# A change to a kernel

A Trainium2 kernel in raw Bass. Each change is traced through the code before it is run; then its result is given, and at the end why.

## The inputs

From the reference program:

~~~python
D_MODEL = 1024
BATCH = 1
SEQ = 256
DEPTH = 1
MEM_LEN = 256
HEAD_DIM = 128
ATTN_HEADS = 6
ATTN_KV_HEADS = 2
ATTN_GROUP = ATTN_HEADS // ATTN_KV_HEADS
WINDOW = 128
BLOCK = 128
ROPE_DIM = HEAD_DIM // 4
ROPE_THETA = 500000.0
LRU_WIDTH = 768
LRU_BLOCKS = 6
LRU_BLOCK_W = LRU_WIDTH // LRU_BLOCKS
CONV_WIDTH = 4
CONV_LEFT = CONV_WIDTH // 2
LRU_C = 8.0
MEM_HEADS = 4
N_BRANCH = 3
PEER_HEADS = 8
PEER_KEYS = 128
PEER_EXPERTS = PEER_KEYS * PEER_KEYS
PEER_QDIM = 256
PEER_HALF = PEER_QDIM // 2
PEER_TOPK = 16
PEER_CHUNK = 128
EPS = 1e-6
NEG_INF = -1e30
ATTN_Q_W = ATTN_HEADS * HEAD_DIM
ATTN_KV_W = ATTN_KV_HEADS * HEAD_DIM
MEM_Q_W = MEM_HEADS * HEAD_DIM
GATE_W = N_BRANCH * D_MODEL
IN_W = ATTN_Q_W + 2 * ATTN_KV_W + 2 * LRU_WIDTH + MEM_Q_W + GATE_W
DEPTH_2 = 2
N_MIXERS = 2
D_FF = 4 * D_MODEL
RMS_EPS = 1e-6
NEG_INF_2 = -1e30
GDN_HEADS = D_MODEL // 128
GDN_DK = 128
GDN_DV = 128
GDN_CONV = 5
GDN_CHUNK = 64
GDN_QKV = GDN_HEADS * (2 * GDN_DK + GDN_DV)
def setup_inputs(seed=0):
    out = dict(first_inputs(seed))
    for name, value in second_inputs(seed + 1).items():
        if name != "x":
            out[name + "_2"] = value
    return out
def setup_inputs(seed=0):
    import zlib
    import numpy as np
    out = dict(_drawn_inputs(seed))
    spreads = {}
    factors = {'g_mix': 2.789,
     'g_mem': 7.456,
     'gate_b': 6.191,
     'attn_sink': 64.0,
     'lru_br': 8.0,
     'lru_bi': 6.516,
     'norm_mix_2': 3.122,
     'norm_final_2': 23.495,
     'rel_bias_2': 50.368,
     'gdn_norm_w_2': 16.45,
     'g_ffn': 8.0,
     'norm_mlp_2': 8.0,
     'dswa_w_in_2': 2.858,
     'dswa_w_out_2': 2.842}
    for name, (base, spread) in spreads.items():
        noise = np.random.default_rng([zlib.crc32(name.encode()), seed]).standard_normal(out[name].shape)
        drawn = base * np.exp(spread * noise) if base else spread * noise
        out[name] = __import__('jax').numpy.asarray(drawn.astype(out[name].dtype))
    for name, factor in factors.items():
        out[name] = (out[name] * factor).astype(out[name].dtype)
    return out
~~~

## The kernel

This version passes the check below. Parts that the changes do not touch are left out, as marked.

~~~python
from contextlib import ExitStack
import numpy as np
import concourse.bass as bass
from concourse import mybir
F32 = mybir.dt.float32
I32 = mybir.dt.int32
U32 = mybir.dt.uint32
F32R = mybir.dt.float32r
ALU = mybir.AluOpType
ACT = mybir.ActivationFunctionType
AX = mybir.AxisListType
P = 128
S = 256
TT = S // P
D = 1024
KC = D // P
# ... lines 17 to 21 left out
HEADS, KV_HEADS, MEM_HEADS = 6, 2, 4
GROUP = HEADS // KV_HEADS
SCALE = float(P) ** -0.5
LRU_B = 6
# ... lines 26 to 30 left out
DS_HEADS, DS_E, DS_PER = 18, 64, 6
DS_DIL = (1, 4, 16)
# ... lines 33 to 94 left out
    before = (i[:, None] <= i[None, :]).astype(np.float32)
# ... lines 96 to 114 left out
    def up(self, instruction):
        instruction.then_inc(self.sem, 1)
        self.n += 1
    def settle(self, eng):
        eng.wait_ge(self.sem, self.turn + self.n)
# ... lines 120 to 141 left out
    def take(self, *dims):
        v = carve(self.k, self.at, *dims)
        self.at += int(np.prod(dims))
        return v
# ... lines 146 to 201 left out
    for tt in range(TT):
# ... lines 203 to 213 left out
def split_lo(k, dve, u, turn=0):
    dve.wait_ge(k.hi_ready, turn + (u - k.whole_units + 1))
    dve.tensor_tensor(k.ring_lo[:, u % RING, :], k.ring[:, u % RING, :], plain(k.w_hi[:, u % 2, :]), ALU.subtract).then_inc(k.lo_ready, 1)
# ... lines 217 to 225 left out
    for tt in range(TT):
# ... lines 227 to 270 left out
class Seam:
    def __init__(self, k, gcol, banks):
# ... lines 273 to 278 left out
        self.sums, self.mean, self.inverse = (k.small[:, at + a:at + b] for a, b in ((0, 4), (4, 6), (6, 8)))
# ... lines 280 to 282 left out
    def turn(self, pe, j):
        pe.wait_ge(self.k.x_added, self.at + j + 1)
        for c in range(2):
            for tt in range(TT):
                last = pe.transpose(self.k.ps[self.banks[j]][:, c * S + tt * P:c * S + (tt + 1) * P],
                                    self.k.x[:, tt, (2 * j + c) * P:(2 * j + c + 1) * P], self.k.ident)
        last.then_inc(self.k.x_turned, 1)
    def round_hi(self, act, j):
        act.wait_ge(self.k.x_turned, self.at + j + 1)
        for c in range(2):
            n = 2 * j + c
            last = act.activation(self.hi[:, n, :], self.k.ps[self.banks[j]][:, c * S:(c + 1) * S], ACT.Copy,
                                  scale=self.gcol[:, n:n + 1])
# ... lines 296 to 307 left out
        for tt in range(TT):
# ... lines 309 to 345 left out
class QuerySeam(Seam):
    def __init__(self, k, gcol, banks):
# ... lines 348 to 350 left out
        self.sums, self.mean, self.inverse, self.roots = (
            k.small[:, a:b] for a, b in ((32, 40), (40, 42), (42, 44), (44, 46)))
# ... lines 353 to 355 left out
        for tt in range(TT):
# ... lines 357 to 359 left out
class DoubleSeam(Seam):
    def __init__(self, k, gcol, banks):
# ... lines 362 to 364 left out
        self.x_sums, self.w_sums, self.mean, self.inner, self.both, self.product = (
            k.small[:, 4 * n:4 * n + 4] for n in range(6))
        self.roots, self.spare = k.small[:, 24:28], k.small[:, 28:29]
# ... lines 368 to 379 left out
    def factors(self, dve, own):
# ... lines 381 to 388 left out
        own.up(dve.scalar_tensor_tensor(out=e, in0=self.w_sums[:, 0:2], scalar=1.0 / D, in1=e, op0=ALU.mult,
                                        op1=ALU.add))
# ... lines 391 to 393 left out
        own.up(dve.scalar_tensor_tensor(out=e, in0=self.w_sums[:, 2:4], scalar=1.0 / D, in1=e, op0=ALU.mult,
                                        op1=ALU.add))
# ... lines 396 to 398 left out
        for tt in range(TT):
            last = dve.tensor_scalar(self.one[:, tt, :], self.k.ident, self.roots[:, 2 + tt:3 + tt], None, ALU.mult)
        last.then_inc(self.one_ready, 1)
    def take_root(self, act):
        act.wait_ge(self.factor_ready, 1)
        act.activation(self.roots, self.both, ACT.Sqrt).then_inc(self.root_ready, 1)
    def normed(self, dve):
        for tt in range(TT):
# ... lines 407 to 419 left out
class LastNorm:
    def __init__(self, k):
        self.k = k
        self.w, self.g_rows, self.junk = carve(k, 26624, TT, D), carve(k, 28672, D), carve(k, 30720, TT, 2, D // 2)
        self.sums, self.mean, self.inverse, self.root = (k.small[:, a:a + 4] for a in (0, 4, 8, 12))
        self.scaled = ctx_sem(k, "last_scaled")
# ... lines 426 to 447 left out
    def take_root(self, act, tt):
        act.wait_ge(self.mean_ready, self.steps_at + tt + 1)
        act.activation(self.root[:, tt:tt + 1], self.inverse[:, tt:tt + 1], ACT.Sqrt).then_inc(self.root_ready, 1)
    def scale_left(self, dve, tt):
        dve.wait_ge(self.root_ready, self.steps_at + tt + 1)
        dve.tensor_scalar(self.k.x[:, tt, 0:512], self.w[:, tt, 0:512], self.root[:, tt:tt + 1], None,
                          ALU.mult).then_inc(self.scaled, 1)
    def scale_right(self, act, tt):
        act.wait_ge(self.root_ready, self.steps_at + tt + 1)
        act.activation(self.k.x[:, tt, 512:D], self.w[:, tt, 512:D], ACT.Copy,
                       scale=self.root[:, tt:tt + 1]).then_inc(self.scaled, 1)
    def store(self, sp):
        for tt in range(TT):
            sp.wait_ge(self.scaled, 2 * (tt + 1))
            sp.dma_start(self.k.out[tt * P:(tt + 1) * P, :], self.k.x[:, tt, :]).then_inc(self.k.x_saved, 16)
        sp.wait_ge(self.k.x_saved, 48)
def norm_roots(k, act, src, junk, st):
    for tt in range(TT):
        act.activation(junk[:, tt, :], src[:, tt, :], ACT.Square,
                       accum_out=st[:, tt:tt + 1]).then_inc(k.squares, 1)
    act.wait_ge(k.mean_ready, k.norms + 1)
    act.activation(st[:, 6:8], st[:, 4:6], ACT.Sqrt).then_inc(k.root_ready, 1)
# ... lines 470 to 500 left out
        own.up(dve.scalar_tensor_tensor(out=p, in0=p, scalar=1.0 / c, in1=t2, op0=ALU.add, op1=ALU.mult))
        own.settle(dve)
    own.up(dve.scalar_tensor_tensor(out=p, in0=p, scalar=1.0, in1=t, op0=ALU.add, op1=ALU.mult))
# ... lines 504 to 510 left out
def done_mark(k, pe, sem):
    pe.matmul(k.ps[7][0:1, 511:512], k.ident[:, 0:1], k.ident[:, 0:1], start=True, stop=True).then_inc(sem, 1)
def mixer_layout(k):
    lay = Layout(k, 0)
# ... lines 515 to 536 left out
def projections(k):
    m, ps, U = k.mix, k.ps, FIRST
    acc, rope_ps, turn_ps = [ps[0], ps[1]], ps[5], [ps[2], ps[3], ps[4], ps[6]]
    lay = Layout(k, m.free_f)
# ... lines 541 to 550 left out
    st = [k.small[:, 8 * n:8 * n + 8] for n in range(2)]
# ... lines 552 to 555 left out
    own = k.steps
# ... lines 557 to 569 left out
    with k.nc.Block() as block:
# ... lines 571 to 581 left out
        def _(pe):
# ... lines 583 to 588 left out
            def turn(n):
                if n == 0:
                    pe.wait_ge(consts_here, 16)
                pe.wait_ge(k.scaled, TT * (n + 1))
                for j in range(4):
                    if n >= 1:
                        pe.wait_ge(open_lo, 4 * (n - 1) + j + 1)
                    for i in range(2):
                        for tt in range(TT):
                            last = pe.transpose(turn_ps[j][:, i * S + tt * P:i * S + (tt + 1) * P],
                                                scaled_rows[n][:, tt, (2 * j + i) * P:(2 * j + i + 1) * P], k.ident)
# ... lines 600 to 614 left out
            for name, units, turned, src, _ in parts:
                for n in range(units):
# ... lines 617 to 624 left out
                    elif turned:
                        unit_T_split(k, pe, U[name] + n, *src, bank)
                    else:
                        unit_N_split(k, pe, U[name] + n, src, [bank[:, 0:S], bank[:, S:2 * S]])
# ... lines 629 to 634 left out
        def _(act):
# ... lines 636 to 639 left out
            def roots(n):
                src, here, _, _ = opened[n]
                act.wait_ge(here, 16)
                for tt in range(TT):
                    act.activation(scaled_rows[n][:, tt, :], src[:, tt, :], ACT.Square,
                                   accum_out=st[n][:, tt:tt + 1]).then_inc(k.squares, 1)
                act.wait_ge(k.mean_ready, n + 1)
                act.activation(st[n][:, 6:8], st[n][:, 4:6], ACT.Sqrt).then_inc(k.root_ready, 1)
            def high(n):
# ... lines 649 to 651 left out
                for j in range(4):
                    act.wait_ge(k.turned, 4 * n + j + 1)
                    for i in range(2):
                        last = act.activation(dst[0][:, 2 * j + i, :], turn_ps[j][:, i * S:(i + 1) * S], ACT.Copy,
                                              scale=g[:, 2 * j + i:2 * j + i + 1])
# ... lines 657 to 663 left out
            for name, units, _, _, dst in parts:
                for n in range(units):
# ... lines 666 to 678 left out
                    if use == 9:
                        act.wait_ge(lam_abs, 1)
                        act.activation(soft[1], soft[0], ACT.Exp, scale=-1.0).then_inc(lam_exp, 1)
                    use += 1
        @block.vector
        def _(dve):
            def rows(n):
# ... lines 686 to 690 left out
                for tt in range(TT):
                    dve.tensor_scalar(scaled_rows[n][:, tt, :], opened[n][0][:, tt, :], st[n][:, 6 + tt:7 + tt], None,
                                      ALU.mult).then_inc(k.scaled, 1)
# ... lines 694 to 788 left out
def attention(k):
    m, ps, U = k.mix, k.ps, FIRST
    acc, score, pt, out_ps, lru_ps = [ps[0], ps[1]], [ps[2], ps[3]], ps[4], ps[6], [ps[5], ps[7]]
    lay = Layout(k, m.free)
    ptS = lay.take(2, 2, S)
    th = lay.take(2, 2, LRU_B, S)
    twice, square = lay.take(2, LRU_B, S), lay.take(LRU_B, S)
    over_xl = Layout(k, m.at_xl)
    prob, window = over_xl.take(2, TT, S), over_xl.take(TT, S)
    stat = k.small[:, 16:48]
    HN, NG, NP = HEADS + MEM_HEADS, 12, 2 * LRU_B
    AFTER_ROOT = 7
    names = ("gate_out", "lru_out", "window_here", "scores", "probs", "pt_ready", "pt_out", "pv_ready",
             "pv_out", "maxed", "exped", "lru_mm", "lru_log", "lru_exp", "lru_in", "lru_root")
    (gate_out, lru_out, window_here, scores, probs, pt_ready, pt_out, pv_ready, pv_out, maxed, exped,
     lru_mm, lru_log, lru_exp, lru_in, lru_root) = k.second_sems = [k.nc.alloc_semaphore(name=n) for n in names]
    k.nc.clear_and_free_semaphores(k.first_sems)
    own = k.steps
# ... lines 807 to 814 left out
    def flat2(ap):
        return ap.rearrange("p h s -> p (h s)")
    def pdhs(ap):
        return ap.rearrange("p d h s -> p (d h s)")
    with k.nc.Block() as block:
# ... lines 820 to 825 left out
        def _(pe):
# ... lines 827 to 850 left out
            def score_mm(t):
                if t >= 2:
                    pe.wait_ge(exped, exps_to(t - 2))
                qT = m.qmT[:, t, :] if is_mem(t) else m.qkT[:, t - MEM_HEADS, :]
                kT = m.kmT[:, t, :] if is_mem(t) else m.qkT[:, HEADS + (t - MEM_HEADS) // GROUP, :]
                for tt in range(TT):
                    last = pe.matmul(score[t % 2][:, tt * S:(tt + 1) * S], qT[:, tt * P:(tt + 1) * P], kT,
                                     start=True, stop=True)
                last.then_inc(scores, 1)
            def turn_probs(t):
                pe.wait_ge(probs, t + 1)
                if t >= 1:
                    pe.wait_ge(pt_out, t)
                for kt in range(TT):
                    for tt in range(TT):
                        last = pe.transpose(pt[:, kt * S + tt * P:kt * S + (tt + 1) * P],
                                            prob[:, t % 2, tt, kt * P:(kt + 1) * P], k.ident)
                last.then_inc(pt_ready, 1)
# ... lines 869 to 873 left out
                v = (m.vm if is_mem(t) else m.va)[:, :, g * P:(g + 1) * P]
                for kt in range(TT):
                    last = pe.matmul(out_ps[:, 0:S], v[:, kt, :], ptS[:, t % 2, kt, :],
                                     start=(kt == 0), stop=(kt == TT - 1))
                last.then_inc(pv_ready, 1)
# ... lines 879 to 892 stand in the diff
        @block.scalar
        def _(act):
            def lru_tanh(pair):
                if pair in (7, NP - 1):
                    act.wait_ge(k.unit_done, lru_place(pair // 8) + 1)
# ... lines 898 to 900 left out
                for d in range(2):
                    at = 24 + (2 * g + d) * LRU_B + h
                    act.activation(th[:, g, d, h, :], lru_ps[pair % 2][:, d * S:(d + 1) * S], ACT.Tanh, scale=0.5,
                                   bias=k.half_b[:, at:at + 1]).then_inc(lru_out, 1)
            def gate_tanh(n):
                act.wait_ge(k.unit_done, gate_place(n) + 1)
                for b in range(2):
                    act.activation(k.gatesT[:, 2 * n + b, :], acc[n % 2][:, b * S:(b + 1) * S], ACT.Tanh,
                                   scale=0.5, bias=k.half_b[:, 2 * n + b:2 * n + b + 1]).then_inc(gate_out, 1)
            def exps(t):
# ... lines 911 to 914 left out
                for tt in range(TT):
                    src = score[t % 2][:, tt * S:(tt + 1) * S] if is_mem(t) else prob[:, t % 2, tt, :]
                    act.activation(prob[:, t % 2, tt, :], src, ACT.Exp,
                                   bias=stat[:, o + 2 + tt:o + 3 + tt], scale=SCALE if is_mem(t) else 1.0,
# ... lines 919 to 921 left out
            def turned_out(t):
                act.wait_ge(pt_ready, t + 1)
                if t >= 2:
                    act.wait_ge(pv_ready, t - 1)
                act.activation(ptS[:, t % 2, :, :], halves(pt[:, :]), ACT.Copy).then_inc(pt_out, 1)
# ... lines 927 to 930 left out
            def decay(d):
                act.wait_ge(lru_log, d + 1)
                act.activation(flat2(th[:, 1, d]), flat2(th[:, 0, d]), ACT.Tanh, scale=-1.0).then_inc(lru_exp, 1)
                act.wait_ge(lru_exp, 2 * d + 1)
                act.activation(flat2(th[:, 0, d]), flat2(th[:, 0, d]), ACT.Exp).then_inc(lru_exp, 1)
            for s in range(NG):
# ... lines 937 to 952 stand in the diff
                    turned_out(s - 1)
                for pair in early_pairs(s):
                    lru_tanh(pair)
                if s in (1, 2):
                    split_hi(k, act, gate_unit(k, s + 1))
                if 1 <= s <= HN:
                    weighed_out(s - 1)
                for pair in late_pairs(s):
# ... lines 961 to 969 stand in the diff
                    act.wait_ge(pv_out, HN)
                    act.activation(m.heads_r, k.branchT[:, 0:HEADS, :], ACT.Copy)
            gate_tanh(NG - 1)
        @block.vector
        def _(dve):
# ... lines 975 to 1016 left out
            def rates(h):
                dve.wait_ge(lru_out, 2 * (h + 1))
                for d in range(2):
                    own.up(dve.tensor_scalar(th[:, 0, d, h, :], th[:, 0, d, h, :], 1.0,
                                             k.rate[:, d * LRU_B + h:d * LRU_B + h + 1], ALU.add, ALU.mult))
            def doubled(d):
                own.settle(dve)
                dve.wait_ge(lru_out, 2 * NP)
                dve.scalar_tensor_tensor(out=flat2(twice[:, d]), in0=flat2(th[:, 1, d]), scalar=1.0,
                                         in1=flat2(m.xc), op0=ALU.add, op1=ALU.mult).then_inc(lru_log, 1)
            a, om = th[:, 0], th[:, 1]
            def rest(d):
                dve.wait_ge(lru_exp, 2 * d + 2)
                own.up(dve.tensor_tensor(flat2(square), flat2(a[:, d]), flat2(a[:, d]), ALU.mult))
                own.settle(dve)
# ... lines 1032 to 1041 stand in the diff
                own.up(dve.tensor_tensor_scan(out=twice[:, 1, h, ::-1], data0=a[:, 1, h, ::-1],
                                              data1=om[:, 1, h, ::-1], initial=0.0, op0=ALU.mult, op1=ALU.add))
            for s in range(NG):
                if s < HN:
                    highest(s)
                if s == 0:
# ... lines 1048 to 1053 stand in the diff
                    for h in range(4):
                        rates(h)
                if s == 2:
                    for h in range(4, LRU_B):
                        rates(h)
                if s in (1, 2):
                    split_lo(k, dve, gate_unit(k, s + 1))
                if s == 3:
                    doubled(0)
# ... lines 1063 to 1070 stand in the diff
                if s == 10:
                    own.settle(dve)
                    own.up(dve.tensor_tensor(flat2(twice[:, 0]), flat2(twice[:, 0]), flat2(twice[:, 1]), ALU.add))
                if s == 11:
                    own.settle(dve)
                    own.up(dve.tensor_tensor(flat2(k.branchT[:, 6:12, :]), flat2(twice[:, 0]), flat2(m.gl), ALU.mult))
# ... lines 1077 to 1080 left out
def merge(k, seam):
    ps, U = k.ps, FIRST
    lay = Layout(k, 0)
# ... lines 1084 to 1091 left out
    own = k.steps
# ... lines 1093 to 1097 left out
    F = U["merge"]
# ... lines 1099 to 1248 left out
def peer(k, begin, seam):
    ps, U = k.ps, FIRST
    F, Q = U["peer"], U["peer_q"]
    k.G = carve(k, 0, KEYS, S)
    lay = Layout(k, EARLY_R * 2 * S)
# ... lines 1254 to 1269 left out
    scaled = lay.take(KC, S)
# ... lines 1271 to 1278 left out
    names = ("keys_here", "q_out", "score_mm", "score_out", "dve_prepared", "act_prepared", "half_done", "crossed", "summed",
# ... lines 1280 to 1282 left out
    (keys_here, q_out, score_mm, score_out, dve_prepared, act_prepared, half_done, crossed, summed, chosen_ready, chosen_turned,
     slots_ready, gelu_out, hot_ready, spread_mm, multiplied, spread_out, combined, weighted_round,
     weighted_ready, bank_done, query_scaled) = (ctx_sem(k, n) for n in names)
    own = k.steps
# ... lines 1287 to 1319 left out
    def tensor(pe):
        def score(h):
# ... lines 1322 to 1333 left out
            last.then_inc(score_mm, 1)
        def up(j):
            if j < 2:
                pe.wait_ge(q_out, PEER_H)
            elif j < EARLY_R:
                pe.wait_ge(gelu_out, j - 1)
            if j < EARLY_R:
                unit_T_split(k, pe, split_unit(j), *h_pair, ps[j % 2])
                return
            def free(nb):
                if j == EARLY_R:
                    pe.wait_ge(gelu_out, EARLY_R - 1 + nb)
                else:
                    pe.wait_ge(summed, 2 * (j - 1 - EARLY_R) + nb + 1)
            unit_T_banks(k, pe, split_unit(j), k.hT_hi, h_swapped, ps[0:2], half_done, free)
# ... lines 1349 to 1390 left out
        for h in range(PEER_H):
# ... lines 1392 to 1397 left out
            if h == 1:
                pe.wait_ge(k.scaled, TT * k.norms + 1)
# ... lines 1400 to 1410 left out
        for n in range(3):
            for tt in range(TT):
                o = (n % 2) * S + tt * P
                last = pe.transpose(ps[4 + n // 2][:, o:o + P], chosen[:, n, tt, :], k.ident)
# ... lines 1415 to 1423 left out
    def scalar(act):
# ... lines 1425 to 1429 left out
        act.activation(begin.roots, begin.inverse, ACT.Sqrt).then_inc(k.root_ready, 1)
        act.wait_ge(k.root_ready, k.norms + 1)
        for h in range(PEER_H + 1):
# ... lines 1433 to 1436 left out
            if h >= 1:
                act.wait_ge(score_mm, h)
                for tt in range(TT):
                    last = act.activation(sc[:, h - 1, tt].rearrange("p q k -> p (q k)"),
                                          ps[2 + (h - 1) % 2][:, tt * S:(tt + 1) * S], ACT.Copy,
                                          scale=begin.roots[:, tt:tt + 1])
# ... lines 1443 to 1446 left out
            if h == 2:
                act.wait_ge(query_scaled, 1)
                act.activation(flat(k.hT_hi), flat(scaled), ACT.Copy).then_inc(k.rounded_out, 1)
        def gelu(j):
            if j < EARLY_R:
                act.wait_ge(k.unit_done, F + j + 1)
                act.activation(flat(k.G[:, 2 * j:2 * j + 2, :]), ps[j % 2][:, :], ACT.Gelu_apprx_tanh)\
# ... lines 1454 to 1457 left out
        def copy(g):
            act.wait_ge(multiplied, g + 1)
            c = 2 * present(g)
            act.activation(slots_of(k.G, g * GROUP_T)[:, c:, :],
# ... lines 1462 to 1480 left out
        round_up = lambda d, at: act.activation(weighted_hi[:, d % 2], k.G[:, at, :], ACT.Copy)\
# ... lines 1482 to 1499 left out
        act.activation(seam.spare, k.ident[:, 0:1], ACT.Sqrt)
        def body(d, i):
# ... lines 1502 to 1508 left out
            round_up(d + 1, bass.ds(i * 8 + 2 * (d + 1), 2))
# ... lines 1510 to 1522 left out
    def vector(dve):
# ... lines 1524 to 1536 left out
        def factor():
# ... lines 1538 to 1544 left out
            for tt in range(TT):
                last = dve.tensor_scalar(begin.one[:, tt, :], k.ident, begin.roots[:, tt:tt + 1], None, ALU.mult)
            last.then_inc(k.scaled, 1)
# ... lines 1548 to 1552 left out
        for n in range(KC):
            turned = ps[begin.banks[n // 2]][:, (n % 2) * S:(n % 2 + 1) * S]
            last = dve.scalar_tensor_tensor(out=scaled[:, n, :], in0=turned, scalar=begin.gcol[:, n:n + 1],
                                            in1=begin.spread, op0=ALU.mult, op1=ALU.mult)
        last.then_inc(query_scaled, 1)
        for h in range(PEER_H):
            if h == 1:
                dve.wait_ge(k.rounded_out, k.rounds + 1)
                dve.wait_ge(k.x_saved, 16)
                dve.tensor_tensor(k.x_r[:, :], flat(scaled), plain(flat(k.hT_hi)), ALU.subtract).then_inc(dve_prepared, 1)
# ... lines 1563 to 1582 left out
        for out_f, src in zip(part_f, half + [where]):
            own.up(dve.tensor_copy(out_f, src))
        own.settle(dve)
        by_16, by_4, in_4, in_16, whole = part_f
        own.up(dve.scalar_tensor_tensor(out=half_f[0], in0=by_4, scalar=float(TOPK - NEAR_A), in1=by_16, op0=ALU.subtract,
                                        op1=ALU.max))
        own.up(dve.scalar_tensor_tensor(out=in_16, in0=whole, scalar=float(NEAR_A * TOPK), in1=in_16, op0=ALU.is_lt,
                                        op1=ALU.mult))
# ... lines 1591 to 1639 left out
        def multiply(g):
# ... lines 1641 to 1644 left out
            at = slots_of(k.G, g * GROUP_T)[:, 0:c, :]
            dve.tensor_tensor(at, at, bank[g][:, :].rearrange("p (t n) -> p n t", t=GROUP_T)[:, 0:c, :],
                              ALU.mult).then_inc(multiplied, 1)
        def combine(j, g):
            t = g * GROUP_T
            dve.wait_ge(gelu_out, j + 1)
            act, at = halves(ps[2 + j % 2][:, :]), k.G[:, 2 * j:2 * j + 2, :]
# ... lines 1652 to 1657 left out
        take = lambda d, at: dve.tensor_tensor(weighted_lo[:, d % 2], k.G[:, at, :], plain(weighted_hi[:, d % 2]),
# ... lines 1659 to 1708 left out
def gdn_layout(k):
    g = k.gdn = Kernel()
    lay = Layout(k, 0)
# ... lines 1712 to 1722 left out
    small = [k.gdn_small[:, n] for n in range(7)]
    g.g, g.beta, g.G, g.negG, g.eG, g.kd, g.nbe = small
# ... lines 1725 to 1741 left out
def gdn_project(k, seam):
# ... lines 1743 to 1746 left out
    lay = Layout(k, g.at_A)
# ... lines 1748 to 1753 left out
    th, rate = lay.take(TT, 16), lay.take(16)
# ... lines 1755 to 1764 left out
    g.scaled, g.evacuated, g.first_z_out, g.cleared = inv_used, gdn_raw, first_z_out, zeros_set
# ... lines 1766 to 1768 left out
    own = k.steps
# ... lines 1770 to 1783 left out
    def conv_side(dve, n, j):
        for b in range(2):
            tap = taps[:, 24 * j + 2 * n + b:24 * j + 2 * n + b + 1]
            src, dst = padded[:, n % 2, b, j:j + S], g.qkvT[:, 2 * n + b, :]
# ... lines 1788 to 1810 left out
    def tensor(pe):
# ... lines 1812 to 1850 left out
        for n in range(10):
# ... lines 1852 to 1858 left out
            if n == 7:
                pe.wait_ge(sums_ready, 1)
                pe.transpose(turned_G, g.G.rearrange("p s h -> p (s h)"), k.ident).then_inc(g_turned, 1)
# ... lines 1862 to 1869 left out
    def scalar(act):
# ... lines 1871 to 1881 left out
        for n in range(12):
# ... lines 1883 to 1886 left out
            for b in range(2):
                act.activation(g.qkvT[:, 2 * n + b, :], halves(ps[n % 2][:, :])[:, b, :], ACT.Copy,
                               scale=taps[:, middle + b:middle + b + 1])
# ... lines 1890 to 1895 left out
            if n == 9:
# ... lines 1897 to 1899 left out
                act.activation(inv_r[lower, :], inv[upper, :], ACT.Sqrt).then_inc(inv_root, 1)
                act.activation(inv[lower, :], inv[upper, :], ACT.Sqrt).then_inc(inv_root, 1)
                act.activation(inv_r[upper, :], inv[upper, :], ACT.Sqrt).then_inc(inv_root, 1)
            if 1 <= n <= 10:
                silu(act, n - 1)
            if n == 3:
                act.wait_ge(ab_mm, 2)
                act.activation(th, b_of, ACT.Tanh, scale=0.5).then_inc(ab_act, 1)
            if n == 4:
                act.wait_ge(dt_abs, 1)
                act.activation(soft[1], soft[0], ACT.Exp, scale=-1.0).then_inc(dt_exp, 1)
            if n == 8:
                act.wait_ge(sums_ready, 3)
                act.activation(g.eG, g.G, ACT.Exp).then_inc(sums_exp, 1)
                act.activation(g.kd, g.kd, ACT.Exp)
                act.wait_ge(g_turned, 1)
                for s in range(4):
                    last = act.activation(g.row_parts[0][0:SYS, s, :], turned_G, ACT.Copy,
                                          scale=g.rows_of[:, s:s + 1])
# ... lines 1919 to 1922 left out
    def vector(dve):
# ... lines 1924 to 1952 left out
        def scale(n):
# ... lines 1954 to 1972 left out
        def sums_out():
            dve.wait_ge(sums_mm, 1)
            total4 = g.total.rearrange("p (s h) -> p s h", s=4)
            dve.tensor_copy(g.G, SUMS[:, 0:32].rearrange("p (s h) -> p s h", s=4)).then_inc(sums_ready, 1)
# ... lines 1977 to 1979 left out
            dve.tensor_scalar(g.negG, g.G, -1.0, None, ALU.mult).then_inc(sums_ready, 1)
            dve.tensor_tensor(g.kd, total4, g.G, ALU.subtract).then_inc(sums_ready, 1)
# ... lines 1982 to 2019 left out
def gdn_solve(k, seam):
# ... lines 2021 to 2033 left out
    lay = Layout(k, g.at_A)
    v1, state = lay.take(2 * H, P), lay.take(2 * H, P)
    rhs, v2 = g.kq.rearrange("p h (d n) -> p (h d) n", d=2), carve(k, g.at_v, 2 * H, P)
    lay = Layout(k, g.at_kdec + 2 * H * S)
# ... lines 2038 to 2051 left out
    own = k.steps
# ... lines 2053 to 2076 left out
    def tensor(pe):
        def keys(h):
            pe.wait_ge(g.scaled, min(6 + h, H))
# ... lines 2080 to 2096 left out
        def natural(h):
            if h >= 2:
                pe.wait_ge(natural_out, h - 1)
            for n, src in enumerate((g.kT, g.vT)):
                for tt in range(TT):
                    last = pe.transpose(NAT[h % 2][:, (2 * n + tt) * P:(2 * n + tt + 1) * P],
                                        src[:, h, tt * P:(tt + 1) * P], k.ident)
            last.then_inc(natural_mm, 1)
        k.whole_units += WHOLE_Z
        for h in range(H):
            if h == 0:
                pe.wait_ge(g.evacuated, H + H // 2)
            elif h == 1:
# ... lines 2110 to 2228 left out
        def read_out(q):
# ... lines 2230 to 2232 left out
            pe.matmul(ps[4 + q][:, :], k.ident, group(from_state, q), start=True, stop=False)
# ... lines 2234 to 2243 left out
        def turn(q):
            pe.wait_ge(o_scaled, q + 1)
            for c in range(4):
                last = pe.transpose(ps[q][:, c * P:(c + 1) * P], o[:, 4 * q + c, :], k.ident)
            last.then_inc(o_turned, 1)
        out_bank = lambda n, tt: ps[(4 + 2 * n + tt) % 8][:, 0:S]
        def out_of(n, tt, parts, heads, final=(2, H - 1)):
# ... lines 2251 to 2281 left out
    def scalar(act):
        for h in range(H):
# ... lines 2284 to 2286 left out
            for s in range(2):
                act.activation(g.dA[:, h % 2, s, :], RA[h % 2][:, s * P:(s + 1) * P], ACT.Exp, scale=-1.0,
                               bias=g.G[:, s, h:h + 1])
            for s in range(4):
                last = act.activation(g.intraT[:, h, s, :], RI[h % 2][:, s * P:(s + 1) * P], ACT.Exp,
                                      bias=g.negG[:, s, h:h + 1])
# ... lines 2293 to 2299 left out
        def natural(h):
            act.wait_ge(natural_mm, h + 1)
            nat = NAT[h % 2]
            for tt in range(TT):
                act.activation(g.kdec[:, h, tt, :], nat[:, tt * P:(tt + 1) * P], ACT.Copy,
                               scale=g.kd[:, 3 * tt, h:h + 1])
            for t in range(2):
                act.activation(g.bv[:, h, t, :], nat[:, (2 + t) * P:(3 + t) * P], ACT.Copy,
                               scale=g.beta[:, t, h:h + 1])
            act.activation(g.bv[:, h, 2:4, :], halves(nat[:, 2 * P:4 * P]), ACT.Copy).then_inc(natural_out, 1)
        act.activation(o_root[:, 0:1], k.ident[:, 0:1], ACT.Silu)
# ... lines 2311 to 2333 left out
        def e_copy(batch, bank):
            act.wait_ge(e_mm, batch + 1)
            for to, _ in blocks:
                last = act.activation(side_E[batch][rows(to)], banked(bank, B, rows(to)), ACT.Copy, scale=-1.0)
            last.then_inc(e_out, 1)
        def wide_copy(batch):
# ... lines 2340 to 2342 left out
            for c in range(2):
                last = act.activation(wide_E[batch % 2][0:Q, c::2, :],
                                      ps[batch][c * Q:(c + 1) * Q, 0:4 * Q].rearrange("p (s n) -> p s n", n=Q),
                                      ACT.Copy, scale=-1.0)
# ... lines 2347 to 2363 left out
        def solution(mm, out, dst, bank, s):
            for q in range(GROUPS):
# ... lines 2366 to 2368 left out
                for hh in range(2):
                    h = 2 * q + hh
                    last = act.activation(dst[:, 2 * h + 1, :], by_way[:, hh, 1, :], ACT.Copy,
                                          scale=g.beta[:, s, h:h + 1])
# ... lines 2373 to 2378 left out
        act.activation(o_root[:, 0:1], k.ident[:, 0:1], ACT.Sqrt)
        for q in range(GROUPS):
            act.wait_ge(qs_mm, q + 1)
            for c in range(4):
                h, tt = 2 * q + c // 2, c % 2
                last = act.activation(from_state[:, 4 * q + c, :], ps[4 + q][:, c * P:(c + 1) * P], ACT.Copy,
                                      scale=g.eG[:, 2 - tt, h:h + 1])
# ... lines 2386 to 2391 left out
        for q in range(GROUPS):
# ... lines 2393 to 2397 left out
            act.activation(o_root[:, 4 * q:4 * q + 4], o_sum[:, 4 * q:4 * q + 4], ACT.Sqrt, scale=1.0 / P,
                           bias=o_eps[:, 0:1]).then_inc(o_roots, 1)
# ... lines 2400 to 2527 left out
def mlp(k, layer, seam, following=None, ending=None):
# ... lines 2529 to 2533 left out
    own = k.steps
# ... lines 2535 to 2559 left out
        def up(i, first):
            for n in range(RING):
                if not first:
                    pe.wait_ge(sum_square, i * (2 * RING) + (2 * (B + n - RING) + 1))
                if first and n == 0:
                    seam.unit(pe, F1, ps[0], 3)
                else:
                    unit_T_wide(k, pe, F1 + n, k.hT_hi, k.h_both, ps[2 * n:2 * n + 2], turn=i * RING)
# ... lines 2568 to 2606 left out
    def scalar(act):
        def turn(i, first, last=False):
            for n in range(RING):
# ... lines 2610 to 2625 left out
                act.activation(mid_hi[:, bass.ds(i * (2 * RING) + 2 * n, 2), :], mid[:, n % 2], ACT.Copy)\
# ... lines 2627 to 2649 left out
    def vector(dve):
# ... lines 2651 to 2654 left out
        def turn(i, first=False, last=False):
            for n in range(RING):
# ... lines 2657 to 2675 left out
                at = bass.ds(i * (2 * RING) + 2 * n, 2)
# ... lines 2677 to 2703 left out
                ending.inverse_mean(dve, own, tt)
                ending.scale_left(dve, tt)
    return Stage(tensor=tensor, scalar=scalar, vector=vector)
def load_bias(k, pool, j, here):
# ... lines 2708 to 2714 stand in the diff
    G, E, J = len(DS_DIL), DS_E, DS_PER
    lay = Layout(k, 0)
    d.qkT = lay.take(18, S)
# ... lines 2718 to 2724 stand in the diff
    stat = k.small[:, 16:48]
    spread, scaled_one = k.slots[:, 0, :], k.slots[:, 1:3, 0:P]
    last_vT = k.slots[:, 0, :]
    LAST_V = F + 13
    names = ("ds_root", "ds_scaled_one", "ds_row_mm", "ds_row_out", "ds_out_of", "tables_here", "bias_mm", "bias_ready", "ds_scores", "ds_scaled", "ds_maxed", "ds_exped",
             "ds_probs", "ds_turned", "ds_pt_out", "ds_pv", "ds_o_round", "ds_o_split")
    (root_ready, one_scaled, row_mm, row_out, ds_out, tables_here, bias_mm, bias_ready, scores, scaled, maxed, exped, probs, turned, pt_out, pv, o_round,
     o_split) = (ctx_sem(k, n) for n in names)
    here = [ctx_sem(k, f"ds_bias_here{n}") for n in range(2)]
    own = k.steps
    V_UNITS = (0, 1, 3, 2, 4)
    early_bank = lambda n: n % 4 if n < 9 else n % 2
    score_bank = lambda p, g, j: ps[2 + j if p else 2 + 2 * g + j]
    out_rows = lambda j: slice(E * (j % 2), E * (j % 2) + E)
    def used_half(flat_unit):
        return flat_unit.rearrange("p (c n) -> p c n", c=8)[:, :, 0:P]
    def low_half(pool, u, part):
        n = u - k.whole_units
        pool.wait_ge(k.hi_ready, n + 1)
        pool.wait_ge(k.lo_ready, n)
        pool.tensor_tensor(part(k.ring_lo[:, u % RING, :]), part(k.ring[:, u % RING, :]),
                           plain(part(k.w_hi[:, u % 2, :])), ALU.subtract).then_inc(k.lo_ready, 1)
    def gpsimd(pool):
        pool.wait_ge(k.unit_done, F)
        pool.dma_start(rel[0:BUCKETS, :], k.args["rel_bias"]).then_inc(tables_here, 16)
        pool.dma_start(hot[0:BUCKETS, :], k.args["hot"]).then_inc(tables_here, 16)
        pool.dma_start(seen[0:DS_HEADS, :], k.args["seen"]).then_inc(tables_here, 16)
        pool.wait_ge(bias_ready, 1)
# ... lines 2753 to 2763 stand in the diff
            bank = ps[early_bank(n)]
            if n >= 9:
                pe.wait_ge(ds_out, n - 1)
            elif n >= 4:
# ... lines 2768 to 2770 left out
            elif n < 9:
# ... lines 2772 to 2787 left out
        def score(p, g):
            if p >= 1:
                pe.wait_ge(scaled, 2 * (G * p + g))
            c = (J * g + 2 * p) // 2
            for tt in range(TT):
                for j in range(2):
                    rows = out_rows(j)
                    last = pe.matmul(score_bank(p, g, j)[:, tt * S:(tt + 1) * S], d.qkT[rows, c, tt * P:(tt + 1) * P],
                                     d.qkT[rows, 9 + c, :], start=True, stop=True)
            last.then_inc(scores, 1)
        def turn(j, groups=range(G)):
            pe.wait_ge(probs, j + 1)
            for g in groups:
                q = G * j + g
                if q >= 2:
                    pe.wait_ge(pt_out, q - 1)
                for kt in range(TT):
                    for tt in range(TT):
                        last = pe.transpose(ps[4 + q % 2][:, kt * S + tt * P:kt * S + (tt + 1) * P],
                                            sc[:, j % 2, g, tt, kt * P:(kt + 1) * P], k.ident)
                last.then_inc(turned, 1)
        def weigh(p, g):
            if p >= 1 and g == 0:
                pe.wait_ge(o_split, 2 * p)
            pe.wait_ge(pt_out, G * (2 * p + 1) + g + 1)
            for kt in range(TT):
                for j in range(2):
                    h = J * g + 2 * p + j
                    last = pe.matmul(ps[6 + g // 2][out_rows(j), (g % 2) * S:(g % 2 + 1) * S],
                                     d.v[:, kt, E * h:E * h + E], ptS[:, j, g, kt, :], start=(kt == 0),
# ... lines 2818 to 2839 left out
        for g in range(G):
# ... lines 2841 to 2857 left out
        def last_v(m):
            hi, lo = unit_parts(k, LAST_V)
            w, h = ((hi, k.hT_hi), (hi, k.hT_lo), (lo, k.hT_hi))[m]
            split_ready(k, pe, LAST_V, m)
# ... lines 2862 to 2882 left out
        for tt in range(TT):
            last = pe.transpose(ps[1][:, S + tt * P:S + (tt + 1) * P], last_vT[:, tt * P:(tt + 1) * P], k.ident)
# ... lines 2885 to 2890 left out
        pe.wait_ge(scaled, 2 * G * 3)
# ... lines 2892 to 2902 left out
        for g in range(G):
# ... lines 2904 to 2939 left out
    def scalar(act):
        def evacuate(n):
            act.wait_ge(k.unit_done, F + n + 1)
            v = V_UNITS[n - 9]
            for tt in range(TT):
                last = act.activation(d.v[:, tt, v * S:(v + 1) * S], ps[n % 2][:, tt * S:(tt + 1) * S], ACT.Copy,
                                      scale=seam.root[:, tt:tt + 1])
            last.then_inc(ds_out, 1)
        def exps(j):
            o = 16 * (j % 2)
            act.wait_ge(maxed, j + 1)
            for tt in range(TT):
                act.activation(sc[:, j % 2, :, tt, :], sc[:, j % 2, :, tt, :], ACT.Exp,
                               bias=stat[:, o + 2 + tt:o + 3 + tt],
                               accum_out=stat[:, o + 4 + tt:o + 5 + tt]).then_inc(exped, 1)
        def turned_out(j, groups=range(G)):
            if j >= 2:
                act.wait_ge(pv, 2 * (j // 2))
            for g in groups:
                q = G * j + g
                act.wait_ge(turned, q + 1)
                act.activation(ptS[:, j % 2, g], halves(ps[4 + q % 2][:, :])[:, :, ::-1], ACT.Copy)\
                   .then_inc(pt_out, 1)
        def last_v_out():
            act.wait_ge(row_mm, 2)
            for tt in range(TT):
                last = act.activation(d.v[:, tt, 4 * S:4 * S + P], ps[1][:, S + tt * P:S + (tt + 1) * P], ACT.Copy,
                                      scale=seam.root[:, tt:tt + 1])
# ... lines 2968 to 2978 left out
        act.activation(seam.root, seam.inverse, ACT.Sqrt).then_inc(root_ready, 1)
# ... lines 2980 to 2989 left out
        turned_out(0, (0, 1))
        split_hi(k, act, F + 12)
        turned_out(0, (2,))
        turned_out(1, (0, 1, 2))
        evacuate(11)
        act.wait_ge(k.w_loaded[LAST_V % RING], 16 * (LAST_V // RING + 1))
        act.wait_ge(k.unit_done, LAST_V - 1)
        act.activation(used_half(k.w_hi[:, LAST_V % 2, :]), used_half(k.ring[:, LAST_V % RING, :]), ACT.Copy)\
# ... lines 2998 to 3002 left out
        turned_out(2)
        turned_out(3)
        split_hi(k, act, O)
        act.wait_ge(k.unit_done, LAST_V + 1)
# ... lines 3007 to 3012 left out
        turned_out(4)
        turned_out(5)
        round_out(2)
        for n in range(2, 5):
            split_hi(k, act, O + n)
        following.round_hi(act, 0)
        split_hi(k, act, O + 5)
        following.round_hi(act, 1)
# ... lines 3021 to 3035 stand in the diff
                        highest(j)
# ... lines 3037 to 3042 stand in the diff
            own.up(dve.tensor_reduce(stat[:, o:o + 2], sc[:, j, g], AX.X, ALU.max))
        def highest(j):
            o = 16 * j
            own.settle(dve)
            dve.tensor_reduce(stat[:, o + 2:o + 4], stat[:, o + 8:o + 8 + 2 * G].rearrange("p (g t) -> p t g", g=G),
# ... lines 3048 to 3059 left out
        def split_out(c):
            for n, (at, src) in enumerate(((slice(c, c + 4, 3), halves(ps[6][:, :])),
                                           (slice(c + 6, c + 7), ps[7][:, 0:S].rearrange("p (a s) -> p a s", a=1)))):
                dve.wait_ge(o_round, 2 * c + n + 1)
                dve.tensor_tensor(d.oT[1][:, at, :], src, plain(d.oT[0][:, at, :]), ALU.subtract)\
# ... lines 3065 to 3082 left out
        for tt in range(TT):
            dve.tensor_scalar(scaled_one[:, tt, :], k.ident, seam.root[:, tt:tt + 1], None, ALU.mult)\
# ... lines 3085 to 3087 left out
        for n in range(9):
            evacuate(n)
            if 1 <= n < 8:
                split_lo(k, dve, F + n + 2)
            if n == 2:
                dve.wait_ge(bias_mm, 1)
# ... lines 3094 to 3100 stand in the diff
        split_lo(k, dve, F + 12)
        biased(1)
        split_out(0)
        weights(2)
        weights(3)
# ... lines 3106 to 3180 left out
def build(nc, args, out):
# ... lines 3182 to 3187 left out
    with ExitStack() as stack:
# ... lines 3189 to 3209 left out
        k.small = sb("small", [P, 64])
# ... lines 3211 to 3216 left out
        k.ident = k.consts[:, CON["ident"]:CON["ident"] + P]
# ... lines 3218 to 3223 left out
        k.scaled, k.turned, k.norm_steps = ctx_sem(k, "scaled"), ctx_sem(k, "turned"), Count(ctx_sem(k, "norm_steps"))
# ... lines 3225 to 3252 left out
def lay_out(i):
# ... lines 3254 to 3278 left out
    ds = np.concatenate([i["dswa_w_in_2"][0], np.zeros((D, P), np.float32)], 1)
    units["ds_in"] = columns(ds)
# ... lines 3281 to 3319 left out
~~~

## The check

Each version is built for the chip and then run in the instruction-level simulator with its race detector on. The run must end, and the outputs must be finite and agree with the reference within bounds. A version can fail by a data race, a semaphore race, a deadlock, NaN or inf, wrong values, a read of memory that it has not written, or a refusal by the build. The simulator fills memory that was never written with NaN and refuses most reads of bytes that still belong to an earlier tile.

## Change 1, to the kernel above

~~~diff
--- before.py
+++ after.py
@@ -879,14 +879,17 @@
             score_mm(0)
             for s in range(NG):
                 gate_half(s, 0)
-                if 1 <= s <= HN:
+                if 1 <= s <= HN and s != AFTER_ROOT:
                     turn_probs(s - 1)
                 for pair in early_pairs(s):
                     lru(pair)
                 gate_half(s, 1)
+                if s == AFTER_ROOT:
+                    turn_probs(s - 1)
+                    score_mm(s + 1)
                 if 1 <= s <= HN:
                     weigh(s - 1)
-                if s + 1 < HN:
+                if s + 1 < HN and s != AFTER_ROOT:
                     score_mm(s + 1)
                 for pair in late_pairs(s):
                     lru(pair)
@@ -937,16 +940,16 @@
                 turn_first = 3 <= s <= HN
                 if s == 0:
                     split_hi(k, act, gate_unit(k, 1))
-                elif s != AFTER_ROOT:
+                else:
                     gate_tanh(s - 1)
-                else:
-                    turned_out(s - 1)
                 if 3 <= s < NG - 1:
                     split_hi(k, act, gate_unit(k, s + 1))
-                if s == AFTER_ROOT:
-                    gate_tanh(s - 1)
-                elif turn_first:
+                if turn_first:
                     turned_out(s - 1)
+                if s == AFTER_ROOT - 1:
+                    act.activation(k.small[:, 60:61], k.ident[:, 0:1], ACT.Sqrt)
+                    act.wait_ge(lru_in, 2)
+                    act.activation(pdhs(th[:, 1]), pdhs(th[:, 1]), ACT.Sqrt, scale=0.25).then_inc(lru_root, 1)
                 if s < HN:
                     exps(s)
                 if 1 <= s <= HN and not turn_first:
@@ -961,9 +964,6 @@
                     lru_tanh(pair)
                 if s in (3, 4):
                     decay(s - 3)
-                if s == AFTER_ROOT - 1:
-                    act.wait_ge(lru_in, 2)
-                    act.activation(pdhs(th[:, 1]), pdhs(th[:, 1]), ACT.Sqrt, scale=0.25).then_inc(lru_root, 1)
                 if s == NG - 1:
                     k.whole_units = 2
                     split_hi(k, act, U["merge"])
@@ -1032,10 +1032,9 @@
                 dve.scalar_tensor_tensor(out=flat2(om[:, d]), in0=flat2(square), scalar=1.0, in1=flat2(om[:, d]),
                                          op0=ALU.add, op1=ALU.mult).then_inc(lru_in, 1)
                 dve.wait_ge(lru_in, d + 1)
-            def driven():
+            def driven(d):
                 dve.wait_ge(lru_root, 1)
-                own.up(dve.tensor_tensor(pdhs(om), pdhs(om), pdhs(twice), ALU.mult))
-                own.settle(dve)
+                own.up(dve.tensor_tensor(flat2(om[:, d]), flat2(om[:, d]), flat2(twice[:, d]), ALU.mult))
             def scan(h):
                 own.up(dve.tensor_tensor_scan(out=twice[:, 0, h, :], data0=a[:, 0, h, :], data1=om[:, 0, h, :],
                                               initial=0.0, op0=ALU.mult, op1=ALU.add))
@@ -1048,6 +1047,8 @@
                     split_lo(k, dve, gate_unit(k, 1))
                 if 3 <= s < NG - 1:
                     split_lo(k, dve, gate_unit(k, s + 1))
+                if s == AFTER_ROOT - 1:
+                    driven(0)
                 if s < HN:
                     weights(s)
                 if s == 1:
@@ -1063,8 +1064,9 @@
                     doubled(1)
                 if s in (4, 5):
                     rest(s - 4)
-                if s == 7:
-                    driven()
+                if s == AFTER_ROOT:
+                    driven(1)
+                    own.settle(dve)
                 if 8 <= s <= 10:
                     scan(2 * (s - 8))
                     scan(2 * (s - 8) + 1)
@@ -2708,7 +2710,7 @@
     G = len(DS_DIL)
     for tt in range(TT):
         src = bass.AP(k.bias_dram.tensor, j * DELTAS + tt * P, [[1, P], [DS_PER * DELTAS, G], [1, S]])
-        pool.dma_start(k.ds.bias[:, j % 2, :, tt * S:(tt + 1) * S], src).then_inc(here, 16)
+        pool.dma_start(k.ds.bias[:, j % 4, :, tt * S:(tt + 1) * S], src).then_inc(here, 16)
 def ds_layer(k, seam, following):
     ps, F, O = k.ps, FIRST["ds_in"], FIRST["ds_out"]
     d = k.ds = Kernel()
@@ -2718,7 +2720,7 @@
     d.v = lay.take(TT, 5 * S)
     d.oT = [k.mid_r.rearrange("p a c s -> p (a c) s")[:, lay.at // S + 9 * n:lay.at // S + 9 * n + 9, :] for n in range(2)]
     lay.take(18, S)
-    bias = d.bias = lay.take(2, G, TT * S)
+    bias = d.bias = lay.take(4, G, TT * S)
     rel, hot, seen, table = (lay.take(n) for n in (DS_HEADS, DELTAS, DELTAS, DELTAS))
     sc = lay.take(2, G, TT, S)
     ptS = lay.take(2, G, 2, S)
@@ -2753,11 +2755,10 @@
         pool.dma_start(k.bias_dram, table[0:DS_HEADS, :]).then_inc(k.bias_stored, 16)
         pool.wait_ge(k.bias_stored, 16)
         for j in range(J):
-            if j >= 2:
-                pool.wait_ge(scaled, 2 * G * (j // 2))
-            if j == 4:
-                low_half(pool, LAST_V, used_half)
-            load_bias(k, pool, j, here[j % 2])
+            if j >= 4:
+                pool.wait_ge(scaled, 2 * G * (j // 2 - 1))
+            load_bias(k, pool, j, here[j // 2 % 2])
+        low_half(pool, LAST_V, used_half)
         low_half(pool, O, lambda flat_unit: flat_unit)
     def tensor(pe):
         def unit(n):
@@ -3021,15 +3022,14 @@
         following.round_hi(act, 2)
     def vector(dve):
         def biased(p):
-            for j in range(2):
-                dve.wait_ge(here[j], 16 * TT * (p + 1))
+            dve.wait_ge(here[p % 2], 2 * 16 * TT * (p // 2 + 1))
             if p >= 1:
                 dve.wait_ge(turned, 2 * G * p)
             for g in range(G):
                 dve.wait_ge(scores, G * p + g + 1)
                 for j in range(2):
                     dve.scalar_tensor_tensor(out=sc[:, j, g].rearrange("p t s -> p (t s)"),
-                                             in0=score_bank(p, g, j)[:, :], scalar=E ** -0.5, in1=bias[:, j, g, :],
+                                             in0=score_bank(p, g, j)[:, :], scalar=E ** -0.5, in1=bias[:, (2 * p + j) % 4, g, :],
                                              op0=ALU.mult, op1=ALU.add).then_inc(scaled, 1)
                     if g == G - 1:
                         highest_of(p, g, j)
@@ -3037,6 +3037,8 @@
                 if g < G - 1:
                     for j in range(2):
                         highest_of(p, g, j)
+                if (p, g) == (0, 1):
+                    split_lo(k, dve, F + 10)
         def highest_of(p, g, j):
             o = 16 * j + 8 + 2 * g
             dve.wait_ge(scaled, 2 * (G * p + g) + j + 1)
@@ -3094,7 +3096,6 @@
                 dve.tensor_tensor(table[0:DS_HEADS, :], ps[6][0:DS_HEADS, :], seen[0:DS_HEADS, :], ALU.add)\
                    .then_inc(bias_ready, 1)
         biased(0)
-        split_lo(k, dve, F + 10)
         weights(0)
         split_lo(k, dve, F + 11)
         weights(1)
~~~

### Trace

1. Hunks in order.
 - PE attention loop: at s = 7 (`AFTER_ROOT`), `turn_probs(6)` and `score_mm(8)` move after `gate_half(7, 1)`, before `weigh(6)`. Touches `pt`, `score[0]`, `prob`.
 - ACT loop: `gate_tanh(s - 1)` always comes first. At s = 6 a one-column Sqrt into `k.small[:, 60:61]` is added, and the wait on `lru_in` and the large Sqrt move before `exps(6)`.
 - ACT tail: the old Sqrt is removed together with its wait.
 - DVE: `driven` is split per direction, with 0 at s = 6 before `weights(6)` and 1 at s = 7 followed by a settle.
 - `load_bias`: slot `j % 4`; `bias` has four slots.
 - Pool: waits only for j >= 4, `here[j // 2 % 2]`, `low_half(LAST_V)` after the loop.
 - DVE `biased`: one wait, slot `(2 * p + j) % 4`, `split_lo(F + 10)` moved inside at (0, 1).

2. PE at s = 7. Can `score_mm(8)` overwrite `score[0]` too soon? It waits `exped >= exps_to(6)`, and ACT issues `exps(6)` in its trip 6. Can `prob` slot 0 be overwritten by t = 8 before `turn_probs(6)` has read it? PE still issues `turn_probs(6)` before `score_mm(8)`, and matmuls complete in program order (the Trainium skill, TensorE page), so `scores` reaching 9 still implies that the transposes ended. At s = 8 the order is `turn_probs(7)`, `weigh(7)`, `score_mm(9)`: each index occurs once. The guard `s != AFTER_ROOT` prevents a second `score_mm(8)`.

3. Does s = 7 form a cycle? PE `turn_probs(6)` waits `probs >= 7`, from DVE `weights(6)` in trip 6. ACT trip 7 runs `gate_tanh(6)` (gate unit 6, finished by PE in trip 6), `split_hi` of gate unit 8, then `turned_out(6)` on `pt_ready >= 7`. PE reaches that after `gate_half(7, 1)`, whose weights were split in trip 6 by ACT and DVE. `weigh(6)` comes after the transposes and needs the copy that ACT makes without waiting on `weigh(6)`: `turned_out(6)` asks `pv_ready >= 5`. No cycle is visible.

4. ACT at s = 6. The Sqrt waits `lru_in >= 2`. DVE gives 1 in `rest(0)` at s = 4 and 2 in `rest(1)` at s = 5; those wait for `lru_exp` 2 and 4, given by `decay(0)` and `decay(1)` at s = 3 and 4. ACT then waits in `exps(6)` for DVE `highest(6)`, the first thing in DVE trip 6. DVE `highest(6)` and `split_lo` precede `driven(0)`, which waits `lru_root >= 1`. The preceding ACT work, `turned_out(5)`, waits for PE `turn_probs(5)`, which waits for `weights(5)` in DVE trip 5. The chain runs forward only.

5. Is `th[:, 1]` still being written by ACT tanh calls? `doubled(0)` at s = 3 waits `lru_out >= 2 * NP` = 24, all of them, and the chain of step 4 starts there. The Sqrt covers both directions before its increment, so `driven(0)` and `driven(1)` read finished roots.

6. `driven(d)` reads `twice[:, d]`, written by `doubled(d)` on the same engine. The Trainium skill's VectorE page says program order alone does not protect such a read. Here `doubled` increments `lru_log`, ACT waits for it in `decay`, increments `lru_exp`, and DVE waits on that in `rest`. `driven(0)` is counted in `own`; the settle after `driven(1)` covers both before `scan` at s = 8. The elementwise product split in two gives the same values, and the scans still touch `twice` only after it.

7. Column 60 of `small`: width 64, `stat` spans 16:48, so it is in bounds and clear of the live statistics. The input `k.ident` is the constant tile. Attention is enclosed in its own `nc.Block()`. The users of 48:64 in lines 273 to 278 are left out; a seam's sums there would be written in a later stage.

8. Space for bias: growth is 2 * 3 * 512 floats = 12 KiB. Sum in floats: 4608 + 2560 + 4608 + 6144 = 17920; `rel` 18; three `DELTAS` rows, whose value is left out but near 511, about 1533; `sc` 3072; `ptS` 3072; the end is near 25615. `LastNorm` carves up to 30720 + 2048 = 32768 in the same arena, so more than 28 KB remains. `oT` lies before `bias` and keeps its offset. `lay.at` there is 7168, a multiple of S, as before.

9. Does `sc` or `ptS`, now 3072 floats higher, meet a previous stage's live data? The pool begins only at `unit_done >= F`. `ptS` is first written after scores, maxima and transposes, well after unit F. The following stage's large buffers are filled after its own matmuls.

10. Bias slots by hand. j = 0, 1: slots 0, 1 on `here[0]`; j = 2, 3: slots 2, 3 on `here[1]`; j = 4, 5: slots 0, 1 on `here[0]`. Each load is two DMAs, 32. Waits: p = 0, `here[0] >= 64`; p = 1, `here[1] >= 64`; p = 2, `here[0] >= 128`. Every threshold is the full sum of what can be in flight, because j = 4 waits `scaled >= 2 * 3 * 1` = 6, which DVE reaches only after its wait of 64 and after the six reads of slots 0 and 1. For j = 5 the value is the same. Neither a partial count nor an overwrite is possible. Reader slots: p = 0 gives 0, 1; p = 1 gives 2, 3; p = 2 gives 0, 1. They agree.

11. `low_half(LAST_V)` lost the wait `scaled >= 12`. Did something rest on it? It waits `hi_ready` for F + 13; ACT gives that after `unit_done >= LAST_V - 1`, so older readers of the ring slot are finished, and after `w_loaded`. Its `lo_ready >= n` waits for DVE `split_lo(F + 12)`, issued before `biased(1)`. `low_half(O)` waits `hi_ready` and `lo_ready` in turn, so increments stay ordered.

12. `split_lo(F + 10)` now sits after g = 1 of `biased(0)`, before the wait `scores >= 3` and before `highest(0)`. Could ACT issue `exps(0)`, waiting for `maxed >= 1`, ahead of `split_hi(F + 10)`? That would be a cycle. ACT lines 2980 to 2989 are left out. What is printed: `turned_out(0, (0, 1))` and `split_hi(F + 12)` follow them, so F + 10 and F + 11 are split within or before. `hi` of F + 10 needs its two-slot predecessor, unit F + 8, whose low half DVE finished at n = 6. No printed line puts an exponential first. For PE the earlier low half only relaxes things. The order of increments on `lo_ready` stays F + 9, 10, 11, 12.

13. Does the insertion break `highest_of`? At g = 1 both of its calls are finished, and the ring tiles are apart from `sc` and `stat`.

14. Weighing: every printed count and order closes. The riskiest new access is the refill of bias slots 0 and 1, closed by `pool.wait_ge(scaled, 2 * G * (j // 2 - 1))`. The remaining exposure is the hidden ACT order of step 12, a possible deadlock. The forecast is that the check is met.

Verdict before the run: it passes the check (chance of passing: 82 in 100).

### Result

The version passed the check. It also gave the right result on a Trainium2 chip.

## Why change 1 passed

A near version failed with a semaphore race:

~~~text
SemaphoreRace: DVE (I-16875) waits for semaphore $253 ds_bias_here0 >= 32, which can be met by Pool (I-4282) (incremented it to 16), Pool (I-4283) (incremented it to 32) and also by Pool (I-4286) (incremented it to 48), Pool (I-4287) (incremented it to 64): on hardware the wait may pass after either.
~~~

From that version to this one:

~~~diff
--- before.py
+++ after.py
@@ -2758,5 +2758,5 @@
             if j >= 4:
                 pool.wait_ge(scaled, 2 * G * (j // 2 - 1))
-            load_bias(k, pool, j, here[j % 2])
+            load_bias(k, pool, j, here[j // 2 % 2])
         low_half(pool, LAST_V, used_half)
         low_half(pool, O, lambda flat_unit: flat_unit)
@@ -3023,6 +3023,5 @@
     def vector(dve):
         def biased(p):
-            for j in range(2):
-                dve.wait_ge(here[j], 16 * TT * (p + 1))
+            dve.wait_ge(here[p % 2], 2 * 16 * TT * (p // 2 + 1))
             if p >= 1:
                 dve.wait_ge(turned, 2 * G * p)
~~~

The riskiest spot is the bias prefetch. Loads j = 0 to 3 now go out with no wait between them, so two loads on one semaphore must belong to the same wait. They do: `here[j // 2 % 2]` gives j = 0, 1 to `ds_bias_here0` and j = 2, 3 to the other. Each load is two DMAs of 16, so a pair adds 64. `2 * 16 * TT * (p // 2 + 1)` asks 64, 64 and 128 for p = 0, 1, 2, always the full sum. Loads 4 and 5 first wait for `scaled` >= 6, which DVE reaches only after passing its wait for 64 and reading slots 0 and 1.

The near version used `here[j % 2]` and waited for 32. With slots for four loads, j = 0 (increments to 16 and 32) and j = 2 (to 48 and 64) were in flight together on `ds_bias_here0`. The message names exactly these four increments against the wait `>= 32`. The original kernel used the same indexing, but `pool.wait_ge(scaled, 2 * G * (j // 2))` held load 2 until `scaled` reached 6.

The deciding rule is in the message, and the Trainium skill's DMA page agrees: two DMAs in flight sharing a semaphore can fill each other's count.

The trace in hindsight. Step 10 decided it: it recounted the pairs and the thresholds 64, 64, 128, the very lines that separate this version from the near one, and the gate of 6, which both versions share. Step 12 left one doubt, the ACT order in left-out lines around `split_hi` of F + 10; the pass shows that no deadlock arises there. Step 7 also rested on left-out lines for column 60 of `small`, step 8 on an estimate of `DELTAS`, and step 11 on the unprinted `RING`. The chip run also gave the right result.

To carry over. When a prefetch is deepened by adding slots and dropping a wait, recount for every DMA semaphore which loads can now be in flight together, and check that each wait counts every load that is ordered neither after the wait nor after the increments it counts.
